# A change to a kernel

A Trainium2 kernel in raw Bass. Each change is traced through the code before it is run; then its result is given, and at the end why.

## The inputs

From the reference program:

~~~python
D_MODEL = 1024
BATCH = 1
SEQ = 128
DEPTH = 1
DEC_BATCH = 1
DEC_SEQ = 512
PAST_LEN = 128
GRID_W = 64
CHUNK = 128
GMLP_WIDTH = 1024
GMLP_GROUPS = 8
GMLP_GROUP_DIM = GMLP_WIDTH // GMLP_GROUPS
SSD_INNER = 2 * D_MODEL
SSD_HEADDIM = 64
SSD_HEADS = SSD_INNER // SSD_HEADDIM
SSD_GROUPS = 4
SSD_HPG = SSD_HEADS // SSD_GROUPS
SSD_STATE = 128
SSD_CONV = 5
SSD_CONV_CH = SSD_INNER + 2 * SSD_GROUPS * SSD_STATE
N_EXPERTS = 16
N_EXPERT_GROUPS = 4
EXPERTS_PER_GROUP = N_EXPERTS // N_EXPERT_GROUPS
TOP_K = 2
D_EXPERT = 512
N_MOD = 6
EPS = 1e-6
IN_PROJ_DIM = 2 * D_MODEL + 2 * GMLP_WIDTH + SSD_INNER + SSD_CONV_CH + 2 * SSD_HEADS
IN_SPLITS = (
    D_MODEL,
    2 * D_MODEL,
    2 * D_MODEL + GMLP_WIDTH,
    2 * D_MODEL + 2 * GMLP_WIDTH,
    2 * D_MODEL + 2 * GMLP_WIDTH + SSD_INNER,
    2 * D_MODEL + 2 * GMLP_WIDTH + SSD_INNER + SSD_CONV_CH,
    2 * D_MODEL + 2 * GMLP_WIDTH + SSD_INNER + SSD_CONV_CH + SSD_HEADS,
)
~~~

The reference program's inputs, by name, type and shape:

~~~text
x_prompt: float32 [1, 128, 1024]
x_sample: float32 [1, 512, 1024]
state_ssd: float32 [1, 1, 2, 32, 64, 128]
c: float32 [1, 1024]
c_ctx: float32 [1024]
w_mod: float32 [1, 1024, 6144]
b_mod: float32 [1, 6144]
norm1_w: float32 [1, 1024]
w_in: float32 [1, 1024, 9280]
gmlp_norm_w: float32 [1, 1024]
gmlp_ws: float32 [1, 8, 128, 128]
gmlp_bs: float32 [1, 8, 128]
conv_w: float32 [1, 5, 3072]
conv_b: float32 [1, 3072]
dt_bias: float32 [1, 2, 32]
a_log: float32 [1, 2, 32]
d_skip: float32 [1, 32]
ssd_norm_w: float32 [1, 2048]
w_branch_a: float32 [1, 1024, 1024]
w_branch_b: float32 [1, 2048, 1024]
w_out: float32 [1, 1024, 1024]
norm2_w: float32 [1, 1024]
router_w: float32 [1024, 16]
router_bias: float32 [16]
w_gate_e: float32 [1, 16, 1024, 512]
w_up_e: float32 [1, 16, 1024, 512]
w_down_e: float32 [1, 16, 512, 1024]
final_norm_w: float32 [1024]
~~~

## The kernel

This version passes the check below. Parts that the changes do not touch are left out, as marked.

~~~python
import concourse.bass as bass
from concourse import mybir
from contextlib import ExitStack
F32 = mybir.dt.float32
F32R = mybir.dt.float32r
BF16 = mybir.dt.bfloat16
I32 = mybir.dt.int32
U32 = mybir.dt.uint32
ALU = mybir.AluOpType
ACT = mybir.ActivationFunctionType
AX = mybir.AxisListType
P = 128
D = 1024
KD = D // P
NC = 5
T = NC * P
LAT = T - P
HALF = T // 2
G = 4
HPG = 8
HEADS = G * HPG
HD = 64
GW = HPG * HD
INNER = G * GW
KI = INNER // P
NE = 16
# ... lines 27 to 32 left out
NMB = 26
BIG = 1.0e30
O_H = 0
O_X = 10240
O_BC = 20480
O_TMP = 28160
O_MG = 33280
O_RAW = 38400
O_HL = 42496
O_K = 50688
# ... lines 43 to 45 left out
class Kit:
# ... lines 47 to 51 left out
        self.ps = ctx.enter_context(nc.psum_tensor("banks", [P, 8, 512], F32))
    def sem(self, name):
        self.sems.append(self.nc.alloc_semaphore(name=name))
        return self.sems[-1]
# ... lines 56 to 64 left out
    def at(self, off, *dims):
        n = 1
        for d in dims:
            n *= d
        first = max(o for o in REGIONS if o <= off)
        end = min(o for o in REGIONS + (ARENA,) if o >= off + n)
        t = self.placed(f"words_{first}_{end}", first, end - first, F32)
        return self.shaped(t[:, off - first:off - first + n], dims)
    def rnd(self, off, *dims):
        n = 1
        for d in dims:
            n *= d
        return self.shaped(self.placed(f"rounded_{off}_{n}", off, n, F32R)[:, :], dims)
# ... lines 78 to 83 left out
    def const(self, name, n=P):
        return self.at(O_K, KOFF["end"])[:, KOFF[name]:KOFF[name] + n]
class Chain:
    def __init__(self, eng, sem):
        self.eng, self.sem, self.n = eng, sem, 0
# ... lines 89 to 106 left out
class Section(Weights):
# ... lines 108 to 123 left out
    def split_hi(self, act, i):
# ... lines 125 to 128 left out
        self.nc.scalar.activation(self.hi[:, i % 2, :], self.raw[:, i % 2, :],
                                  ACT.Copy).then_inc(self.hi_ready, 1)
    def split_lo(self, dve, i):
# ... lines 132 to 135 left out
        self.nc.vector.tensor_tensor(self.lo[:, i % 2, :], self.raw[:, i % 2, :],
                                     self.hi[:, i % 2, :].bitcast(F32), ALU.subtract).then_inc(self.lo_ready, 1)
# ... lines 138 to 150 left out
        last = nc.tensor.matmul(out, lhs[1](k), rhs[0](k), start=False, stop=(k == nk - 1))
# ... lines 152 to 154 left out
        last = split3(nc, out(h), [lambda k, x=x: x[:, k, t * P:(t + 1) * P] for x in w],
                      [lambda k, x=x: x[:, k, h * HALF:(h + 1) * HALF] for x in moving], nk)
    return last
def token_part(nc, w, c, half, stationary, out):
    for k in range(4):
        kk = 4 * half + k
        rows = [x[:, kk, c * P:(c + 1) * P] for x in stationary]
        nc.tensor.matmul(out, rows[0], w[0][:, k, :], start=(kk == 0), stop=False)
        nc.tensor.matmul(out, rows[0], w[1][:, k, :], start=False, stop=False)
        last = nc.tensor.matmul(out, rows[1], w[0][:, k, :], start=False, stop=(kk == KD - 1))
# ... lines 165 to 169 left out
def stage_gmlp(kit, stream, io, scr):
    nc, ps = kit.nc, kit.ps
# ... lines 172 to 181 left out
    AS = kit.at(O_TMP + 4136, 2, KD, 2)
# ... lines 183 to 187 left out
    ident, sel = kit.const("ident"), kit.const("sel", 2)
# ... lines 189 to 214 left out
    with nc.Block() as block:
        @block.sync
        def _(sp):
# ... lines 218 to 220 left out
            sp.dma_start(kit.at(O_K, KOFF["end"]), io["consts"]).then_inc(s_k, 16)
# ... lines 222 to 237 left out
        def _(pool):
# ... lines 239 to 242 left out
            rows = [(scr["xs"], b) for b in range(NMB + 1)] + [(scr["ys"], b) for b in range(NE, NMB)]
            for dst, b in rows:
                pool.dma_start(dst[b * P:(b + 1) * P, :].rearrange("p (a d) -> p a d", a=2),
                               zero.unsqueeze(1).broadcast_to([P, 2, 512])).then_inc(s_zo, 16)
            pool.wait_ge(s_zo, 16 * len(rows))
        @block.tensor
        def _(pe):
# ... lines 250 to 276 left out
            def first_tile(k):
# ... lines 278 to 282 left out
                for c in range(NC):
                    rows = [v[:, k, c * P:(c + 1) * P] for v in ht]
# ... lines 285 to 340 left out
        def _(act):
# ... lines 342 to 355 left out
            for j in range(4):
                act.wait_ge(s_row, j + 1)
                nc.scalar.activation(row[:, j * 512:(j + 1) * 512], ps[:, RB[j], :], ACT.Copy).then_inc(s_part, 1)
            w.split_hi(act, 0)
            for k in range(KD):
# ... lines 361 to 365 left out
                for st, src, cols in ((0, first, slice(0, P)), (1, rest, slice(P, T))):
                    nc.scalar.activation(xfull[:, k % 2, cols], src, ACT.Identity, scale=AS[:, 1, k, st:st + 1],
                                         bias=AS[:, 0, k, st:st + 1]).then_inc(s_full, 1)
# ... lines 369 to 400 left out
            for g in range(KD):
# ... lines 402 to 407 left out
                nc.scalar.activation(ya_hi[:, g, :], full[:, g % 2, :], ACT.Copy).then_inc(s_split, 1)
        @block.vector
        def _(dve):
# ... lines 411 to 426 left out
            bias = lambda q: bcol[:, q, :].unsqueeze(2).broadcast_to([P, KD, 2])
            nc.vector.tensor_tensor(AS[:, 1, :, :], v[:, 1, :, :], bias(1), ALU.add).then_inc(s_cols, 1)
            nc.vector.tensor_tensor(AS[:, 0, :, :], v[:, 0, :, :], bias(0), ALU.add).then_inc(s_cols, 1)
# ... lines 430 to 434 left out
            for k in range(KD):
# ... lines 436 to 438 left out
                nc.vector.tensor_tensor(lo[:, k, :], xfull[:, k % 2, :], hi[:, k, :].bitcast(F32),
                                        ALU.subtract).then_inc(s_hsplit, 1)
# ... lines 441 to 457 left out
            for g in range(KD):
# ... lines 459 to 470 left out
                nc.vector.tensor_tensor(ya_lo[:, g, :], f, ya_hi[:, g, :].bitcast(F32), ALU.subtract).then_inc(s_n, 1)
# ... lines 472 to 504 left out
def stage_conv(kit, stream, io):
    nc, ps = kit.nc, kit.ps
# ... lines 507 to 510 left out
    X, Bt = kit.at(O_X, NC, INNER), kit.at(O_BC + 5120, NC, G * P)
    BCT = kit.at(O_BC, 2 * G, T)
    ht = [kit.rnd(o, KD, T) for o in (O_H, O_H + 5120)]
    ident = kit.const("ident")
# ... lines 515 to 520 left out
    bias = kit.at(O_BC + 1536, 1)[0:64]
# ... lines 522 to 524 left out
    DT, A = kit.at(O_TMP + 4480, NC, 64), kit.at(O_TMP + 4800, NC, 64)
    d_in, d_hl, d_pe, d_act, d_dve = (kit.sem("d_" + x) for x in ("in", "split", "pe", "act", "dve"))
    DT_STEPS = 16
    with nc.Block() as block:
        @block.sync
        def _(sp):
            sp.dma_start(raw, io["w_dt"]).then_inc(d_in, 16)
            sp.dma_start(bias, io["dt_bias"]).then_inc(d_in, 16)
# ... lines 533 to 538 left out
        def _(pe):
            def turn(i):
                for t in range(2):
# ... lines 542 to 547 left out
                    for c in range(NC):
                        o = ps[:, 4 + 2 * t + c // 4, (c % 4) * P:(c % 4 + 1) * P]
                        last = nc.tensor.transpose(o, dest(tile)[:, c * P:(c + 1) * P], ident)
# ... lines 551 to 558 left out
            for c in range(NC):
                last = nc.tensor.transpose(ps[:, 2, c * 64:(c + 1) * 64], dtT[:, c * P:(c + 1) * P], ident[0:64, 0:64])
# ... lines 561 to 576 left out
        def _(act):
            act.wait_ge(d_in, 48)
            nc.scalar.activation(whi, raw, ACT.Copy).then_inc(d_hl, 1)
            act.wait_ge(d_pe, 1)
            nc.scalar.activation(dtT.rearrange("p (h n) -> p h n", h=2), ps[0:64, 0:2, 0:HALF], ACT.Identity,
                                 bias=bias).then_inc(d_act, 1)
            act.wait_ge(d_pe, 2)
            nc.scalar.activation(dx, ps[:, 2, 0:320], ACT.Copy).then_inc(d_act, 1)
            nc.scalar.activation(e, ps[:, 2, 0:320], ACT.Abs).then_inc(d_act, 1)
            act.wait_ge(d_act, 3)
            nc.scalar.activation(e, e, ACT.Exp, scale=-1.0).then_inc(d_act, 1)
            nc.scalar.activation(alog, alog, ACT.Exp).then_inc(d_act, 1)
            act.wait_ge(s_in, 32)
            act.wait_ge(s_pad, 3)
            def take_turned(i):
                for t in range(2):
# ... lines 593 to 596 left out
                    src = ps[:, 4 + 2 * t:6 + 2 * t, :].rearrange("p a b -> p (a b)")[:, 0:T].rearrange("p (c n) -> p c n", c=NC)
                    d = X[:, :, tile * P:(tile + 1) * P] if tile < 16 else Bt[:, :, (tile - 16) * P:(tile - 15) * P]
                    nc.scalar.activation(d, src, ACT.Copy).then_inc(s_x, 1)
            for i in range(n):
                if w.exists(i + 1):
                    w.split_hi(act, i + 1)
                for t in range(2):
# ... lines 604 to 606 left out
                    for a, b, o in ((0, P, 2), (P, HALF, 4)):
                        nc.scalar.activation(pre[:, t, a + o:b + o], ps[:, 2 * t, a:b], ACT.Copy).then_inc(s_pre, 1)
                    nc.scalar.activation(pre[:, t, HALF + 4:T + 4], ps[:, 2 * t + 1, 0:HALF], ACT.Copy).then_inc(s_pre, 1)
                if i:
                    take_turned(i - 1)
                for t in range(2):
# ... lines 613 to 616 left out
                    for a, b, o in ((0, P, 0), (P, T, 2)):
                        nc.scalar.activation(dest(tile)[:, a:b], acc[:, t, a + o:b + o], ACT.Silu,
                                             bias=cb[:, tile:tile + 1]).then_inc(s_silu, 1)
            take_turned(n - 1)
        @block.vector
        def _(dve):
            ch = Chain(dve, d_dve)
            dve.wait_ge(d_hl, 1)
            nc.vector.tensor_tensor(wlo, raw, whi.bitcast(F32), ALU.subtract).then_inc(d_hl, 1)
# ... lines 626 to 642 left out
            dt = DT.rearrange("p c h -> p (c h)")
            ch.step(nc.vector.scalar_tensor_tensor(out=dt, in0=q, scalar=2.0, in1=r, op0=ALU.mult, op1=ALU.add))
            ch.sync()
            ch.step(nc.vector.scalar_tensor_tensor(out=A, in0=DT, scalar=-1.0,
                                                   in1=alog.unsqueeze(1).broadcast_to([P, NC, 64]),
# ... lines 648 to 653 left out
            for i in range(n):
                if w.exists(i + 1):
                    w.split_lo(dve, i + 1)
                for t in range(2):
# ... lines 658 to 661 left out
                    for k in range(TAPS):
                        src, tap = pre[:, t, k:k + W0 - 4], cw[:, tile, k:k + 1]
                        if k == 0:
                            nc.vector.tensor_scalar(acc[:, t, :], src, tap, None, ALU.mult).then_inc(s_cv, 1)
                        else:
                            dve.wait_ge(s_cv, TAPS * tile + k)
                            nc.vector.scalar_tensor_tensor(out=acc[:, t, :], in0=src, scalar=tap, in1=acc[:, t, :],
                                                           op0=ALU.mult, op1=ALU.add).then_inc(s_cv, 1)
def stage_gates(kit, stream, scr):
    nc, ps = kit.nc, kit.ps
    zs = kit.at(O_TMP, NC, 512)
    gs = kit.at(O_TMP + NC * 512, 2, T)
    ht = [kit.rnd(o, KD, T) for o in (O_H, O_H + 5120)]
# ... lines 675 to 737 left out
                for t in range(2):
                    pool.wait_ge(s_sig, 2 * i + t + 1)
                    pool.dma_start(scr["gb"][2 * i + t], gs[:, t, :]).then_inc(s_gout[t], 16)
            for c in range(NC):
                pool.wait_ge(s_out[c], 8 * nz)
            for t in range(2):
                pool.wait_ge(s_gout[t], 16 * ng)
def stage_ssd(kit, io, scr, out):
# ... lines 746 to 758 stand in the diff
    OF = kit.at(O_TMP + 1792, 2, 2, 256)
    YK = kit.at(O_TMP + 2816, 2, 256)
# ... lines 761 to 790 stand in the diff
    states = ctx_states + fwd + bwd
    NX, NF = len(ctx_states), len(ctx_states) + len(fwd)
    bank_of = lambda x: 7 if x >= NF or x % 2 else 6
    hb = lambda c: (hB0, hB1)[(4 - c) % 2]
    x_at = {}
    for x, (d, c, g) in enumerate(bwd):
        x_at[subs.index((c, g, 0))] = NF + x
    cols = lambda g: slice(g * GW, (g + 1) * GW)
    heads4 = lambda g, q: slice(g * HPG + 4 * q, g * HPG + 4 * q + 4)
    byhead = lambda v, n: v.rearrange("p (h n) -> p h n", h=n)
    def weigh(eng, ops, x):
        d, c, g = states[x]
        if x >= 2:
            eng.wait_ge(state_product, x - 1)
        ops.tensor_tensor(byhead(XD[:, x % 2, :], HPG), byhead(X[:, c, cols(g)], HPG),
                          DD[:, d, c, g * HPG:(g + 1) * HPG].unsqueeze(2).broadcast_to([P, HPG, HD]),
                          ALU.mult).then_inc(rows_weighed[x % 2], 1)
    NP = 3 * D // P
    early = {x: i for i, x in enumerate(range(3, NF, 4))}
    EARLY = len(early)
    at_sub = {}
    for i in range(NP - EARLY):
        at_sub[i * NS // (NP - EARLY)] = EARLY + i
    with nc.Block() as block:
        @block.sync
        def _(sp):
# ... lines 817 to 824 left out
            sp.dma_start(hF[:, 0, :], io["state_t"][0]).then_inc(states_loaded, 16)
            sp.dma_start(hB0, io["state_t"][1]).then_inc(states_loaded, 16)
            sp.dma_start(DSK, io["d_skip"].partition_broadcast(P)).then_inc(states_loaded, 16)
            for x, (d, c, g) in enumerate(ctx_states):
                sp.wait_ge(context_state, x + 1)
                sp.dma_start(out["state"][d, cols(g), :].rearrange("(q p) n -> p q n", p=P),
                             SO[:, x % 2, :].rearrange("p (q n) -> p q n", q=4)).then_inc(state_stored[x % 2], 16)
            for i in range(NP):
                if i + 2 < NP:
                    load_piece(i + 2)
                sp.wait_ge(mod_taken, i + 1)
                sp.dma_start(scr["mod"][:, P * i:P * (i + 1)], MR[0:2, i % 2, :]).then_inc(mod_stored[i % 2], 16)
            for j in range(2):
                sp.wait_ge(state_stored[j], 16 * NX // 2)
# ... lines 839 to 877 stand in the diff
                d, c, g = states[x]
                pe.wait_ge(rows_weighed[x % 2], x // 2 + 1)
                if x >= NF:
                    pe.wait_ge(state_carried, x - NX)
                elif x >= NX + 2:
                    pe.wait_ge(state_carried, x - NX - 1)
                elif x >= 2:
                    pe.wait_ge(context_state, x - 1)
                b, bt = bank_of(x), Bt[:, c, g * P:(g + 1) * P]
                if x < NX:
                    for q in range(4):
                        last = nc.tensor.matmul(ps[:, b, q * P:(q + 1) * P], XD[:, x % 2, q * P:(q + 1) * P], bt,
                                                start=True, stop=True)
                else:
                    last = nc.tensor.matmul(ps[:, b, :], bt, XD[:, x % 2, :], start=True, stop=True)
# ... lines 893 to 906 stand in the diff
                        pe.wait_ge(cb_masked, 2 * (gi - 1))
                    pe.wait_ge(mod_taken, EARLY + sum(i < j - 1 for i in at_sub))
                    nc.tensor.matmul(ps[:, 4, (gi % 2) * P:(gi % 2 + 1) * P], BT[:, g, c * P:(c + 1) * P],
                                     CT[:, g, c * P:(c + 1) * P], start=True, stop=True).then_inc(cb_done, 1)
            def modulate(i, masked=0):
                pe.wait_ge(mod_weights[i % 2], 32 * (i // 2 + 1))
                if i:
                    pe.wait_ge(mod_taken, i)
                if masked:
                    pe.wait_ge(cb_masked, 2 * masked)
                o = ps[0:2, 4, 256 + (i % 2) * P:256 + (i % 2 + 1) * P]
                for k in range(KD):
                    nc.tensor.matmul(o, sc.rearrange("p (k s) -> p k s", s=2)[:, k, :], WM[:, i % 2, k * P:(k + 1) * P],
                                     start=(k == 0), stop=False)
                nc.tensor.matmul(o, kit.const("one")[0:1, 0:2], BM[0:1, i % 2, :], start=False, stop=True).then_inc(mod_done, 1)
            for n, (mask, d) in enumerate(sums):
                o = ps[:, n // 3, (n % 3) * 160:(n % 3 + 1) * 160]
                last = nc.tensor.matmul(o, mask, A[:, :, 32 * d:32 * d + 32], start=True, stop=True)
            last.then_inc(sums_done, 1)
            pe.wait_ge(cond_silu, 1)
            for x in range(NF):
# ... lines 928 to 934 stand in the diff
                    prepare(j + 1)
                if j in x_at:
                    state(x_at[j])
# ... lines 938 to 944 stand in the diff
                if c:
                    pe.wait_ge(state_carried, NF - NX + 4 * (4 - c))
# ... lines 947 to 965 stand in the diff
            for x in range(NX):
                act.wait_ge(state_product, x + 1)
# ... lines 968 to 1007 stand in the diff
            def carry(x):
                d, c, g = states[x]
                if d == 0:
                    src, dst = hF[:, c - 1, cols(g)], hF[:, c, cols(g)]
                else:
                    src, dst = hb(c)[:, cols(g)], hb(c - 1)[:, cols(g)]
                    dve.wait_ge(y_done, 8 * (4 - c))
                dec = EX[:, 3 * d + 2, c, g * HPG:(g + 1) * HPG].unsqueeze(2).broadcast_to([P, HPG, HD])
                n = x - NX
                nc.vector.tensor_tensor(byhead(HT_[:, x % 2, :], HPG), byhead(src, HPG), dec, ALU.mult).then_inc(scales_done, 1)
                dve.wait_ge(scales_done, 3 + n)
                dve.wait_ge(state_product, x + 1)
                nc.vector.tensor_tensor(dst, HT_[:, x % 2, :], ps[:, bank_of(x), :], ALU.add).then_inc(state_carried, 1)
# ... lines 1021 to 1025 left out
            dve.wait_ge(scales_done, 2)
# ... lines 1027 to 1030 left out
                    take_modulation(early[x])
            weigh(dve, nc.vector, NX + 1)
            dve.wait_ge(states_loaded, 48)
            for x in range(NX, NF):
                if x >= NX + 4:
                    dve.wait_ge(state_carried, x - NX - 3)
                carry(x)
                if x % 2 and x + 2 < NF:
                    weigh(dve, nc.vector, x + 2)
                if x in early:
                    take_modulation(early[x])
# ... lines 1042 to 1091 stand in the diff
                    take_modulation(at_sub[j])
                if j in x_at:
                    x = x_at[j]
                    dve.wait_ge(state_carried, x - NX - 3)
                    carry(x)
            take_y(NS - 1)
def stage_norm_y(kit, stream, io, scr):
    nc, ps = kit.nc, kit.ps
    X = kit.at(O_X, NC, INNER)
    Z = [kit.at(O_HL + o, INNER) for o in (UNIT, 3 * UNIT)]
    hi, lo = kit.rnd(O_H, KI, T), kit.rnd(O_BC, KI, T)
    nw, ssq, rr = kit.at(O_TMP + 2560, KI), kit.at(O_TMP + 2580, NC * G), kit.at(O_TMP + 2600, NC * G)
    sq = kit.at(O_TMP + 2656, GW)
    ident = kit.const("ident")
# ... lines 1106 to 1110 left out
    with nc.Block() as block:
# ... lines 1112 to 1122 left out
        def _(pool):
            pool.wait_ge(s_y, 1)
            for c in range(1, NC):
                pool.wait_ge(s_z[c % 2], 16 * (c // 2 + 1))
                nc.gpsimd.tensor_tensor(X[:, c, :], X[:, c, :], Z[c % 2], ALU.mult).then_inc(s_y, 1)
        @block.tensor
        def _(pe):
            for c in range(NC):
                for g in range(G):
# ... lines 1132 to 1134 left out
                    for q in range(4):
                        k = 4 * g + q
                        last = nc.tensor.transpose(ps[:, bank(c, g), q * P:(q + 1) * P], X[:, c, k * P:(k + 1) * P], ident)
                    last.then_inc(s_tr, 1)
        @block.scalar
        def _(act):
            def squares(c):
                act.wait_ge(s_y, c + 1)
                for g in range(G):
                    if c or g:
                        act.wait_ge(s_sq, G * c + g)
                    nc.scalar.activation(sq, X[:, c, g * GW:(g + 1) * GW], ACT.Square,
# ... lines 1147 to 1153 left out
            for c in range(NC):
                if c + 1 < NC:
                    squares(c + 1)
                for g in range(G):
                    act.wait_ge(s_tr, G * c + g + 1)
                    for q in range(4):
                        k = 4 * g + q
                        nc.scalar.activation(hi[:, k, c * P:(c + 1) * P], ps[:, bank(c, g), q * P:(q + 1) * P],
                                             ACT.Copy, scale=nw[:, k:k + 1]).then_inc(s_hi, 1)
# ... lines 1163 to 1166 left out
        def _(dve):
            def mean(c):
                sl = slice(c * G, (c + 1) * G)
                dve.wait_ge(s_sq, G * (c + 1))
                nc.vector.tensor_scalar(ssq[:, sl], ssq[:, sl], 1.0 / GW, EPS, ALU.mult, ALU.add).then_inc(s_ms, 1)
                dve.wait_ge(s_ms, 2 * c + 1)
                nc.vector.reciprocal(rr[:, sl], ssq[:, sl]).then_inc(s_ms, 1)
            def scale(c):
                dve.wait_ge(s_root, c + 1)
                for g in range(G):
                    v = X[:, c, g * GW:(g + 1) * GW]
                    nc.vector.tensor_scalar(v, v, rr[:, c * G + g:c * G + g + 1], None, ALU.mult).then_inc(s_r, 1)
            dve.wait_ge(s_z[0], 16)
            nc.vector.tensor_tensor(X[:, 0, :], X[:, 0, :], Z[0], ALU.mult).then_inc(s_y, 1)
            mean(0)
            scale(0)
            for c in range(NC):
                if c + 1 < NC:
                    mean(c + 1)
                for g in range(G):
                    dve.wait_ge(s_hi, KI * c + 4 * g + 4)
                    for q in range(4):
                        k, src = 4 * g + q, slice(c * P, (c + 1) * P)
                        nc.vector.scalar_tensor_tensor(out=lo[:, k, src], in0=ps[:, bank(c, g), q * P:(q + 1) * P],
                                                       scalar=nw[:, k:k + 1], in1=hi[:, k, src].bitcast(F32),
                                                       op0=ALU.mult, op1=ALU.subtract).then_inc(s_lo, 1)
                    if g == 1 and c + 1 < NC:
                        scale(c + 1)
            w.split_lo(dve, 0)
def stage_branch_b(kit, stream, scr):
    nc = kit.nc
    y = [kit.rnd(o, KI, T) for o in (O_H, O_BC)]
    MG = kit.at(O_MG, KD, T)
    hi, lo = kit.rnd(O_X, KD, T), kit.rnd(O_X + 5120, KD, T)
    gate, v = kit.at(O_TMP + 2560, 2, T), kit.at(O_TMP + 3840, 2, T)
# ... lines 1202 to 1204 left out
    with nc.Block() as block:
# ... lines 1206 to 1220 left out
        def _(act):
            for i in range(8):
# ... lines 1223 to 1225 left out
                nc.scalar.activation(hi[:, i, :], v[:, i % 2, :], ACT.Copy).then_inc(s_hi, 1)
        @block.vector
        def _(dve):
            for i in range(8):
# ... lines 1230 to 1237 left out
                nc.vector.tensor_tensor(lo[:, i, :], v[:, i % 2, :], hi[:, i, :].bitcast(F32), ALU.subtract).then_inc(s_lo, 1)
                dve.wait_ge(s_lo, i + 1)
T_G2, T_FN, T_RT = O_TMP, O_TMP + 2048, O_TMP + 3072
class Routing:
    def __init__(self, kit):
# ... lines 1243 to 1245 left out
        self.bias = kit.at(T_RT + 64, NE)
        self.work = T_RT + 64 + NE
def stage_out(kit, stream, io, scr, ex):
    nc, ps = kit.nc, kit.ps
    x2, h2 = kit.at(O_H, NC, D), kit.at(O_H + 5120, NC, D)
    merged = [kit.rnd(o, KD, T) for o in (O_X, O_X + 5120)]
# ... lines 1252 to 1259 left out
    ident = kit.const("ident")
    w = stream.section(4)
    (s_in, s_x, s_pe, s_x2, s_p, s_a2, s_sq, s_rt, s_ms, s_h2, s_tr, s_ht, s_rr, s_sc) = (
        kit.sem("o_" + v) for v in ("in", "x", "chunk", "x2", "product", "scale", "squares", "root", "mean", "h2",
                                    "turned", "ht", "router", "scores"))
    with nc.Block() as block:
        @block.sync
        def _(sp):
            sp.dma_start(x2, scr["xp"].rearrange("(c p) d -> p c d", p=P)).then_inc(s_x, 16)
            for q, dst in enumerate((G1, S2, A2)):
                for st in range(2):
                    sp.dma_start(dst[:, st, :], scr["mod"][st:st + 1, q * D:(q + 1) * D].partition_broadcast(P)).then_inc(s_in, 16)
            sp.dma_start(N2, io["norm2"].partition_broadcast(P)).then_inc(s_in, 16)
            sp.dma_start(FN, io["fnorm"].partition_broadcast(P)).then_inc(s_in, 16)
            sp.dma_start(Routing(kit).bias, io["router_b"].partition_broadcast(P)).then_inc(s_in, 16)
# ... lines 1275 to 1322 left out
        def _(act):
            for i in range(3):
                w.split_hi(act, i + 1)
            def take_turned(c):
# ... lines 1327 to 1329 left out
                nc.scalar.activation(hT[:, c % 2, :, :].rearrange("p k n -> p (k n)"),
                                     ps[:, 5:7, :].rearrange("p a b -> p (a b)"), ACT.Copy).then_inc(s_ht, 1)
# ... lines 1332 to 1381 left out
def stage_route(kit, io, scr, ex):
    nc, ps = kit.nc, kit.ps
# ... lines 1384 to 1386 left out
    at = [r.work]
# ... lines 1388 to 1418 left out
    with nc.Block() as block:
# ... lines 1420 to 1440 left out
        def _(act):
# ... lines 1442 to 1445 left out
            for h in range(2):
                act.wait_ge(s_mod, (h + 1) * NP // 2)
                nc.scalar.activation(MR[0:2, h * 512:(h + 1) * 512], ps[0:2, 2 + h, :], ACT.Copy).then_inc(s_row, 1)
        @block.vector
        def _(dve):
            ch = Chain(dve, s_v)
            tt = nc.vector.tensor_tensor
# ... lines 1453 to 1461 left out
            do(nc.vector.tensor_copy(ltb, kit.const("lt")))
# ... lines 1463 to 1496 left out
            src, dst = ext, ca
            for sh in (1, 2, 4, 8):
                do(nc.vector.tensor_copy(dst[:, 0:sh], src[:, 0:sh]))
                do(tt(dst[:, sh:NE], src[:, sh:NE], src[:, 0:NE - sh], ALU.add))
                src, dst = dst, (cb if dst is ca else ca)
# ... lines 1502 to 1566 left out
class Experts:
    def __init__(self, kit):
        self.kit, self.nc = kit, kit.nc
        self.raw = [kit.at(O_RAW + UNIT * q, UNIT) for q in range(6)]
        self.rows = O_X + 6 * UNIT
# ... lines 1572 to 1575 left out
    def source(self, io, e, q):
        w = io[("wg", "wu", "wd")[q // 2]]
        src = w[e] if isinstance(e, int) else w[bass.ds(e, 1)].rearrange("a p d -> (a p) d")
# ... lines 1579 to 1589 left out
    def split_hi(self, act, u, j, q, free=None):
# ... lines 1591 to 1595 left out
        self.nc.scalar.activation(self.hi[:, q % 3, :], self.raw[q], ACT.Copy).then_inc(self.hi_ready, 1)
    def split_lo(self, dve, u, j, q, free=None, hi_ready=None, ops=None):
# ... lines 1598 to 1603 left out
        (ops or self.nc.vector).tensor_tensor(self.lo[:, q % 3, :], self.raw[q], self.hi[:, q % 3, :].bitcast(F32),
                                     ALU.subtract).then_inc(self.lo_ready, 1)
def stage_experts(kit, io, scr, ex):
    nc, ps = kit.nc, kit.ps
# ... lines 1608 to 1612 left out
    ident = kit.const("ident")
# ... lines 1614 to 1623 left out
    after = lambda u, j: (1, j) if u == 0 else (0, j.plus(1))
    before = lambda u, j: (1, j.plus(-1)) if u == 0 else (0, j)
    count = lambda u, j, more=0: j.times(2, u + 1 + more)
    zero = Pair(None, 0)
    with nc.Block() as block:
# ... lines 1629 to 1747 left out
        def _(act):
            n = inner(act)
            last_pair = Pair(n, 1)
            def take_rows(u, j):
# ... lines 1752 to 1754 left out
                nc.scalar.activation(HB[0].rearrange("p k n -> p (k n)"), ps[:, 6:8, :].rearrange("p a b -> p (a b)"),
                                     ACT.Copy).then_inc(rows_hi, 1)
# ... lines 1757 to 1761 left out
            def take_product(u, j):
# ... lines 1763 to 1765 left out
                nc.scalar.activation(AT_[0].rearrange("p k n -> p (k n)"), ps[:, 6, :], ACT.Copy).then_inc(product_hi, 1)
# ... lines 1767 to 1800 left out
        def _(dve):
            n = inner(dve)
            last_pair = Pair(n, 1)
            tt = nc.vector.tensor_tensor
# ... lines 1805 to 1848 left out
def stage_combine(kit, scr, out):
# ... lines 1850 to 1860 left out
    with nc.Block() as block:
# ... lines 1862 to 1912 left out
        def _(sp):
            for c in range(NC):
                sp.wait_ge(s_n, c + 1)
                dst = out["y_prompt"] if c == 0 else out["y_sample"][(c - 1) * P:c * P, :]
# ... lines 1917 to 1924 left out
        kit, scr = Kit(nc, ctx), scratch(nc)
# ... lines 1926 to 2011 left out
~~~

## The check

Each version is built for the chip and then run in the instruction-level simulator with its race detector on. The run must end, and the outputs must be finite and agree with the reference within bounds. A version can fail by a data race, a semaphore race, a deadlock, NaN or inf, wrong values, a read of memory that it has not written, or a refusal by the build. The simulator fills memory that was never written with NaN and refuses most reads of bytes that still belong to an earlier tile.

## Change 1, to the kernel above

~~~diff
--- before.py
+++ after.py
@@ -746,13 +746,11 @@
     nc, ps = kit.nc, kit.ps
     hF, hB0 = kit.at(O_H, 4, INNER), kit.at(O_H + 4 * INNER, INNER)
     hB1 = kit.at(O_HL, INNER)
-    RH, RL = kit.rnd(O_HL + 2048, 4, 512), kit.rnd(O_HL + 4096, 4, 512)
-    GX, TT = (kit.at(O_HL + 6144 + 1024 * j, 2, 512) for j in range(2))
-    M = GX
-    SO = TT
+    E = kit.at(O_HL + 2048, 6, 512)
+    XT = kit.at(O_HL + 5120, 6, 256)
+    SO = kit.at(O_HL + 6656, 2, 512)
     XD = kit.at(O_K + 848, 2, 512)
-    gtr, ltr = kit.rnd(O_K + 1872, P), kit.rnd(O_K + 2000, P)
-    AH = kit.rnd(O_TMP + 3360, NC, 64)
+    NCS = kit.at(O_TMP + 3360, 2, NC, 32)
     EX = kit.at(O_TMP, 6, NC, 32)
     DD = kit.at(O_TMP + 960, 2, NC, 32)
     CB = kit.at(O_TMP + 1280, 2, 2, P)
@@ -761,30 +759,28 @@
     DSK = kit.at(O_TMP + 3328, 32)
     HT_ = kit.at(O_RAW, 2, 512)
     V1 = kit.at(O_RAW + 1024, 2, 256)
+    V2 = kit.at(O_K + 1872, 256)
     WM, BM, MR = kit.at(O_RAW + 1536, 2, 1024), kit.at(O_RAW + 3584, 2, P), kit.at(O_RAW + 3840, 2, P)
     cond, sc = kit.at(O_TMP + 4384, 16), kit.at(O_TMP + 4400, 16)
     DT, A = kit.at(O_TMP + 4480, NC, 64), kit.at(O_TMP + 4800, NC, 64)
     X, Bt = kit.at(O_X, NC, INNER), kit.at(O_BC + 5120, NC, G * P)
     BT, CT = kit.at(O_BC, G, T), kit.at(O_BC + 2560, G, T)
     sums = [(kit.const(m), d) for m, d in (("le", 0), ("gt", 0), ("one", 0), ("ge", 1), ("lt", 1), ("one", 1))]
-    le, ge, gt, lt = (kit.const(m) for m in ("le", "ge", "gt", "lt"))
-    names = ("states_loaded", "sums_done", "exps_done", "scales_done", "low_decays", "seg_done", "seg_exp",
-             "upper_scaled", "cb_done", "cb_masked", "both_scaled", "matrix_ready", "y_done", "skip_ready",
-             "y_steps", "state_product", "state_carried", "context_state")
-    (states_loaded, sums_done, exps_done, scales_done, low_decays, seg_done, seg_exp, upper_scaled,
-     cb_done, cb_masked, both_scaled, matrix_ready, y_done, skip_ready, y_steps, state_product,
-     state_carried, context_state) = (
-        kit.sem("s_" + x) for x in names)
+    le, ge = kit.const("le"), kit.const("ge")
+    names = ("states_loaded", "sums_done", "exps_done", "scales_done", "sums_spread", "decays_done", "rows_timed",
+             "cb_done", "cb_masked", "matrix_ready", "off_done", "off_scaled", "y_done", "skip_ready", "y_steps", "rest_ready", "state_product",
+             "state_carried", "context_state")
+    (states_loaded, sums_done, exps_done, scales_done, sums_spread, decays_done, rows_timed,
+     cb_done, cb_masked, matrix_ready, off_done, off_scaled, y_done, skip_ready, y_steps, rest_ready, state_product,
+     state_carried, context_state) = (kit.sem("s_" + x) for x in names)
     state_stored = [kit.sem(f"s_state_stored{j}") for j in range(2)]
     y_whole = kit.sem("y_whole")
     rows_weighed = [kit.sem(f"s_weighed{j}") for j in range(2)]
-    a_split, high_decays = kit.sem("s_a_split"), kit.sem("s_r_high")
     cond_loaded, cond_silu, mod_done, mod_taken = (kit.sem("s_" + x) for x in ("cond", "cond_silu", "mod", "mod_row"))
     mod_weights, mod_stored = ([kit.sem(f"s_{x}{j}") for j in range(2)] for x in ("mod_weights", "mod_stored"))
     chunks = [4, 3, 2, 1, 0]
     subs = [(c, g, q) for c in chunks for g in range(G) for q in range(2)]
     NS, NL = len(subs), 32
-    ev = lambda j: 5 * j if j <= NL else 5 * NL + 2 * (j - NL)
     ctx_states = [(d, 0, g) for d in range(2) for g in range(G)]
     fwd = [(0, c, g) for c in (1, 2, 3) for g in range(G)]
     bwd = [(1, c, g) for c in (4, 3, 2) for g in range(G)]
@@ -839,39 +835,43 @@
                 sp.wait_ge(mod_stored[j], 16 * NP // 2)
         @block.gpsimd
         def _(pool):
-            def decays(j):
+            def time_rows(j):
                 c, g, q = subs[j]
-                if j >= 2:
-                    pool.wait_ge(seg_done, j - 1)
-                for d, mask in ((0, le), (1, ge)):
-                    hs = heads4(g, q)
-                    av = A[:, c, 32 * d + hs.start:32 * d + hs.stop]
-                    nc.gpsimd.tensor_tensor(byhead(RL[:, 2 * d + j % 2, :], 4), av.unsqueeze(2).broadcast_to([P, 4, P]),
-                                            mask.unsqueeze(1).broadcast_to([P, 4, P]), ALU.mult).then_inc(low_decays, 1)
+                if j >= 3:
+                    pool.wait_ge(y_done, j - 2)
+                hs = heads4(g, q).start
+                rows = byhead(X[:, c, g * GW + q * 256:g * GW + (q + 1) * 256], 4)
+                dt = DT[:, c, :].rearrange("p (d h) -> p d h", d=2)[:, :, hs:hs + 4]
+                nc.gpsimd.tensor_tensor(XT[:, 2 * (j % 3):2 * (j % 3) + 2, :].rearrange("p d (h n) -> p d h n", h=4),
+                                        rows.unsqueeze(1).broadcast_to([P, 2, 4, HD]),
+                                        dt.unsqueeze(3).broadcast_to([P, 2, 4, HD]), ALU.mult).then_inc(rows_timed, 1)
             def finish_y(j):
                 c, g, q = subs[j]
-                pool.wait_ge(y_steps, ev(j + 1))
-                nc.gpsimd.tensor_tensor(X[:, c, g * GW + q * 256:g * GW + (q + 1) * 256], V1[:, j % 2, :],
-                                        OF[:, j % 2, 1, :], ALU.add).then_inc(y_whole, 1)
+                pool.wait_ge(off_scaled, j + 1)
+                pool.wait_ge(skip_ready, j + 1)
+                nc.gpsimd.tensor_tensor(V2, YK[:, j % 2, :], OF[:, j % 2, 1, :], ALU.add).then_inc(rest_ready, 1)
+                pool.wait_ge(y_steps, j + 1)
+                pool.wait_ge(rest_ready, j + 1)
+                nc.gpsimd.tensor_tensor(X[:, c, g * GW + q * 256:g * GW + (q + 1) * 256], V1[:, j % 2, :], V2,
+                                        ALU.add).then_inc(y_whole, 1)
             pool.wait_ge(scales_done, 2)
-            pool.wait_ge(a_split, 4)
             for x in range(0, NF, 2):
                 weigh(pool, nc.gpsimd, x)
-            decays(0)
-            decays(1)
+            time_rows(0)
+            time_rows(1)
             pool.wait_ge(states_loaded, 48)
             for j, (c, g, q) in enumerate(subs):
-                if j + 2 < NS:
-                    decays(j + 2)
                 if j in x_at:
                     weigh(pool, nc.gpsimd, x_at[j])
-                if j >= 2:
-                    pool.wait_ge(y_steps, ev(j - 1))
+                if j >= NL + 2:
+                    pool.wait_ge(y_steps, j - 1)
                 nc.gpsimd.tensor_tensor(byhead(YK[:, j % 2, :], 4), byhead(X[:, c, g * GW + q * 256:g * GW + (q + 1) * 256], 4),
                                         DSK[:, heads4(g, q)].unsqueeze(2).broadcast_to([P, 4, HD]),
                                         ALU.mult).then_inc(skip_ready, 1)
-                if 2 <= j < NL + 2:
-                    finish_y(j - 2)
+                if j + 2 < NS:
+                    time_rows(j + 2)
+                if 1 <= j < NL + 1:
+                    finish_y(j - 1)
         @block.tensor
         def _(pe):
             def state(x):
@@ -893,14 +893,14 @@
                 last.then_inc(state_product, 1)
             def prepare(j):
                 c, g, q = subs[j]
-                pe.wait_ge(low_decays, 2 * j + 2)
-                if j >= 2:
-                    pe.wait_ge(seg_exp, j - 1)
-                pe.wait_ge(high_decays, 8 * (j + 1))
-                for n, (mask, R) in enumerate(((gtr, RH[:, j % 2, :]), (gtr, RL[:, j % 2, :]),
-                                               (ltr, RH[:, 2 + j % 2, :]), (ltr, RL[:, 2 + j % 2, :]))):
-                    last = nc.tensor.matmul(ps[:, j % 2, :], mask, R, start=(n == 0), stop=(n == 3))
-                last.then_inc(seg_done, 1)
+                for d, mask in ((0, le), (1, ge)):
+                    if j:
+                        pe.wait_ge(decays_done, 8 * j - 4 + 4 * d)
+                    for h in range(4):
+                        n = 32 * d + heads4(g, q).start + h
+                        last = nc.tensor.matmul(ps[:, d, h * P:(h + 1) * P], A[:, c, n:n + 1].broadcast_to([P, P]), mask,
+                                                start=True, stop=True)
+                    last.then_inc(sums_spread, 1)
                 if q == 0:
                     gi = j // 2
                     if gi >= 2:
@@ -928,7 +928,7 @@
                 state(x)
                 if x in early:
                     modulate(early[x])
-            pe.wait_ge(exps_done, 2)
+            pe.wait_ge(exps_done, 4)
             prepare(0)
             for j, (c, g, q) in enumerate(subs):
                 if j + 1 < NS:
@@ -938,7 +938,7 @@
                 if j in at_sub:
                     modulate(at_sub[j], min((j + 1) // 2, NS // 2 - 1) + 1)
                 if j >= 2:
-                    pe.wait_ge(y_steps, ev(j - 1))
+                    pe.wait_ge(y_steps, j - 1)
                 elif j == 0:
                     pe.wait_ge(states_loaded, 48)
                     pe.wait_ge(state_carried, NF - NX)
@@ -947,19 +947,24 @@
                     ct = CT[:, g, c * P:(c + 1) * P]
                     w4 = slice(g * GW + q * 256, g * GW + (q + 1) * 256)
                     nc.tensor.matmul(ps[:, 5 + j % 2, 0:256], ct, hF[:, c - 1, w4], start=True, stop=True)
-                    nc.tensor.matmul(ps[:, 5 + j % 2, 256:512], ct, hb(c)[:, w4], start=True, stop=True)
-                pe.wait_ge(matrix_ready, j + 1)
+                    nc.tensor.matmul(ps[:, 5 + j % 2, 256:512], ct, hb(c)[:, w4], start=True, stop=True).then_inc(off_done, 1)
+                pe.wait_ge(rows_timed, j + 1)
+                pe.wait_ge(matrix_ready, 2 * j + 2)
                 for h in range(4):
-                    x0 = g * GW + q * 256 + (h // 2) * P
-                    last = nc.tensor.matmul(ps[:, 2 + j % 2, h * P:(h + 1) * P], M[:, j % 2, h * P:(h + 1) * P],
-                                            X[:, c, x0:x0 + P], start=True, stop=True)
+                    o = ps[:, 2 + j % 2, h * HD:(h + 1) * HD]
+                    for d in range(2):
+                        b = 2 * (j % 3) + d
+                        last = nc.tensor.matmul(o, E[:, b, h * P:(h + 1) * P], XT[:, b, h * HD:(h + 1) * HD],
+                                                start=(d == 0), stop=(d == 1))
                 last.then_inc(y_done, 1)
         @block.scalar
         def _(act):
             act.wait_ge(cond_loaded, 16)
             nc.scalar.activation(sc, cond, ACT.Silu).then_inc(cond_silu, 1)
-            nc.scalar.activation(AH, A, ACT.Copy).then_inc(a_split, 1)
             act.wait_ge(sums_done, 1)
+            for n in range(2):
+                nc.scalar.activation(NCS[:, n, :, :].rearrange("p c h -> p (c h)"), ps[:, n, 0:160],
+                                     ACT.Copy, scale=-1.0).then_inc(exps_done, 1)
             for n in range(2):
                 nc.scalar.activation(EX[:, 3 * n:3 * n + 3, :, :].rearrange("p a b c -> p (a b c)"), ps[:, n, 0:480],
                                      ACT.Exp).then_inc(exps_done, 1)
@@ -968,40 +973,20 @@
                 if x >= 2:
                     act.wait_ge(state_stored[x % 2], 16 * (x // 2))
                 nc.scalar.activation(SO[:, x % 2, :], ps[:, bank_of(x), :], ACT.Copy).then_inc(context_state, 1)
-            def decays(j):
-                c, g, q = subs[j]
-                if j >= 2:
-                    act.wait_ge(seg_done, j - 1)
-                for d, mask in ((0, le), (1, ge)):
+            for j, (c, g, q) in enumerate(subs):
+                if j >= 3:
+                    act.wait_ge(y_done, j - 2)
+                for d in range(2):
+                    act.wait_ge(sums_spread, 2 * j + d + 1)
                     for h in range(4):
-                        hs = 32 * d + heads4(g, q).start + h
-                        nc.scalar.activation(RH[:, 2 * d + j % 2, h * P:(h + 1) * P], mask, ACT.Copy,
-                                             scale=AH[:, c, hs:hs + 1].bitcast(F32)).then_inc(high_decays, 1)
-            act.wait_ge(a_split, 1)
-            decays(0)
-            decays(1)
+                        n = heads4(g, q).start + h
+                        nc.scalar.activation(E[:, 2 * (j % 3) + d, h * P:(h + 1) * P], ps[:, d, h * P:(h + 1) * P], ACT.Exp,
+                                             bias=NCS[:, d, c, n:n + 1]).then_inc(decays_done, 1)
             for j in range(2):
                 act.wait_ge(state_stored[j], 16 * NX // 2)
-            for j, (c, g, q) in enumerate(subs):
-                act.wait_ge(seg_done, j + 1)
-                if j >= 2:
-                    act.wait_ge(y_done, j - 1)
-                nc.scalar.activation(GX[:, j % 2, :], ps[:, j % 2, :], ACT.Exp).then_inc(seg_exp, 1)
-                act.wait_ge(cb_masked, 2 * (j // 2) + 2)
-                for h in range(4):
-                    dt = DT[:, c, g * HPG + 4 * q + h:g * HPG + 4 * q + h + 1]
-                    nc.scalar.activation(TT[:, j % 2, h * P:(h + 1) * P], CB[:, (j // 2) % 2, 0, :], ACT.Copy,
-                                         scale=dt).then_inc(upper_scaled, 1)
-                if j + 2 < NS:
-                    decays(j + 2)
         @block.vector
         def _(dve):
-            nc.vector.tensor_copy(gtr, gt).then_inc(a_split, 1)
-            nc.vector.tensor_copy(ltr, lt).then_inc(a_split, 1)
-            dve.wait_ge(sums_done, 1)
-            dve.wait_ge(a_split, 3)
-            nc.vector.tensor_tensor(A, A, AH.bitcast(F32), ALU.subtract).then_inc(a_split, 1)
-            dve.wait_ge(exps_done, 2)
+            dve.wait_ge(exps_done, 4)
             for d in range(2):
                 nc.vector.tensor_tensor(DD[:, d, :, :], DT[:, :, 32 * d:32 * d + 32], EX[:, 3 * d + 1, :, :],
                                         ALU.mult).then_inc(scales_done, 1)
@@ -1042,50 +1027,41 @@
             def masks(gi):
                 dve.wait_ge(cb_done, gi + 1)
                 src = ps[:, 4, (gi % 2) * P:(gi % 2 + 1) * P]
-                if gi >= 2:
-                    dve.wait_ge(upper_scaled, 8 * (gi - 1))
-                    dve.wait_ge(both_scaled, 8 * (gi - 1))
                 nc.vector.tensor_tensor(CB[:, gi % 2, 0, :], src, le, ALU.mult).then_inc(cb_masked, 1)
                 nc.vector.tensor_tensor(CB[:, gi % 2, 1, :], src, ge, ALU.mult).then_inc(cb_masked, 1)
+            def scale_off(j):
+                c, g, q = subs[j]
+                if j >= 2:
+                    dve.wait_ge(y_whole, j - 1)
+                dve.wait_ge(off_done, j + 1)
+                scale = EX.rearrange("p (d a) c h -> p d a c h", d=2)[:, :, 0, c, heads4(g, q)]
+                nc.vector.tensor_tensor(OF[:, j % 2, :, :].rearrange("p d (h n) -> p d h n", h=4),
+                                        ps[:, 5 + j % 2, :].rearrange("p (d h n) -> p d h n", d=2, h=4),
+                                        scale.unsqueeze(3).broadcast_to([P, 2, 4, HD]), ALU.mult).then_inc(off_scaled, 1)
             def take_y(j):
                 c, g, q = subs[j]
-                w4 = slice(g * GW + q * 256, g * GW + (q + 1) * 256)
-                v = ps[:, 2 + j % 2, :].rearrange("p (a n) -> p a n", a=2)
-                n = ev(j)
                 dve.wait_ge(y_done, j + 1)
-                dve.wait_ge(skip_ready, j + 1)
-                dst = V1[:, j % 2, :] if c else X[:, c, w4]
-                if c and j >= 2:
-                    dve.wait_ge(y_whole, j - 1)
+                v = ps[:, 2 + j % 2, 0:256]
                 if c:
-                    for d in range(2):
-                        nc.vector.tensor_tensor(byhead(OF[:, j % 2, d, :], 4), byhead(ps[:, 5 + j % 2, 256 * d:256 * d + 256], 4),
-                                                EX[:, 3 * d, c, heads4(g, q)].unsqueeze(2).broadcast_to([P, 4, HD]),
-                                                ALU.mult).then_inc(y_steps, 1)
-                for e in range(2):
-                    o = e * (P + HD)
-                    nc.vector.tensor_tensor(dst.rearrange("p (a e n) -> p a e n", a=2, e=2)[:, :, e, :], v[:, :, o:o + HD],
-                                            YK[:, j % 2, :].rearrange("p (a e n) -> p a e n", a=2, e=2)[:, :, e, :],
+                    dve.wait_ge(off_scaled, j + 1)
+                    nc.vector.tensor_tensor(V1[:, j % 2, :], v, OF[:, j % 2, 0, :], ALU.add).then_inc(y_steps, 1)
+                else:
+                    dve.wait_ge(skip_ready, j + 1)
+                    nc.vector.tensor_tensor(X[:, c, g * GW + q * 256:g * GW + (q + 1) * 256], v, YK[:, j % 2, :],
                                             ALU.add).then_inc(y_steps, 1)
-                if c:
-                    dve.wait_ge(y_steps, n + 4)
-                    nc.vector.tensor_tensor(dst, dst, OF[:, j % 2, 0, :], ALU.add).then_inc(y_steps, 1)
             masks(0)
             for j, (c, g, q) in enumerate(subs):
                 if j % 2 and j + 1 < NS:
                     masks((j + 1) // 2)
-                dve.wait_ge(upper_scaled, 4 * j + 4)
                 dve.wait_ge(cb_masked, 2 * (j // 2) + 2)
-                for h in range(4):
-                    dt = DT[:, c, 32 + g * HPG + 4 * q + h:32 + g * HPG + 4 * q + h + 1]
-                    tt = TT[:, j % 2, h * P:(h + 1) * P]
-                    nc.vector.scalar_tensor_tensor(out=tt, in0=CB[:, (j // 2) % 2, 1, :], scalar=dt, in1=tt,
-                                                   op0=ALU.mult, op1=ALU.add).then_inc(both_scaled, 1)
-                dve.wait_ge(both_scaled, 4 * j + 4)
-                dve.wait_ge(seg_exp, j + 1)
-                if j >= 2:
-                    dve.wait_ge(y_done, j - 1)
-                nc.vector.tensor_tensor(M[:, j % 2, :], TT[:, j % 2, :], GX[:, j % 2, :], ALU.mult).then_inc(matrix_ready, 1)
+                for d in range(2):
+                    dve.wait_ge(decays_done, 8 * j + 4 * d + 4)
+                    e = E[:, 2 * (j % 3) + d, :].rearrange("p (h t) -> p h t", h=4)
+                    nc.vector.scalar_tensor_tensor(out=e, in0=e, scalar=1.0,
+                                                   in1=CB[:, (j // 2) % 2, d, :].unsqueeze(1).broadcast_to([P, 4, P]),
+                                                   op0=ALU.min, op1=ALU.mult).then_inc(matrix_ready, 1)
+                if c:
+                    scale_off(j)
                 if j:
                     take_y(j - 1)
                 if j in at_sub:
~~~

### Trace

1. Hunks in order.
 - Buffers: `RH`, `RL`, `GX`, `TT`, `M`, `gtr`, `ltr`, `AH` go. `E`, `XT`, `SO` stand in O_HL, `NCS` replaces `AH`, and `V2` stands on the old `gtr`/`ltr` words.
 - Names: semaphores are renamed, and `ev` goes.
 - Pool: `decays` becomes `time_rows`, `finish_y` has two adds, the loop is reordered.
 - PE: `prepare` writes banks 0 and 1, one per direction. The off matmuls gain `off_done`. The y matmuls use 64 columns and two directions.
 - ACT: `NCS` is written, and eight `Exp` per tile write `E`.
 - DVE: the split of A goes; `masks` loses its waits on `upper_scaled` and `both_scaled`; `scale_off` is new; `take_y` is one add; the matrix is made in place in `E`.

2. Space, in words from O_HL. hB1 is 0–2048, E 2048–5120, XT 5120–6656, SO 6656–7680, and the region ends at 50688−42496 = 8192. NCS is 2·5·32 = 320 words, 3360–3680 in O_TMP, below `cond` at 4384. V2 is O_K+1872 to 2128, where XD ends and ltr ended. `at` also bounds V2 by ARENA, whose value is left out. No printed line shows an overlap.

3. Is the decay formula right? `prepare` has lhsT = A[k] broadcast over columns and rhs = mask, so out[s,t] = sum over k of A[k]·mask[k,t], the same on every partition s. NCS is −sum of mask[k,s]·A[k], from ps[:, n, 0:160]; `sums` puts le/d=0 first in bank 0 and ge/d=1 first in bank 1. The bias gives exp(cs[t]−cs[s]). Forward this is the sum over s<k≤t, and backward over t≤k<s, as the gt·le and lt·ge products gave. The head indices agree: A uses 32d+head, NCS uses [d, c, head].

4. What about the masked half? There the exponent is positive and can reach inf. `op0=ALU.min` with 1.0 makes it 1, and the masked CB is 0, so the product is 0 rather than NaN. On the kept half the value is at most 1 apart from rounding. An inf can be held in E for a while; the input range is left out, and the stated check concerns the outputs. This stays a small risk. Cancellation of fp32 cumulative sums costs little at plausible sizes.

5. Is A still intact? The subtraction that turned A into its low part is gone, so `prepare` reads full A. `alog` and DT come from an earlier block.

6. Start-up. ACT: sums_done 1, two NCS copies, two EX exps, so exps_done reaches 4. PE waits 4 before `prepare(0)` overwrites banks 0 and 1. DVE waits 4 before reading EX. ACT's own read of NCS as bias follows sums_spread ≥ 1, which follows PE's wait of 4. That closes the same-engine read after write.

7. Banks 0/1. Tile j, d=0 waits decays_done 8j−4: tile j−1's first four exps. d=1 waits 8j: all eight. For j=1 these are 4 and 8; for j=39, 308 and 312. ACT waits sums_spread 2j+d+1. No bank is shared at once, and each counter has one incrementing engine.

8. E slots. ACT at tile 3 waits y_done 1, so PE has finished tile 0, whose matrices DVE had finished. DVE waits decays_done 8j+4d+4; PE waits matrix_ready 2j+2. At j=39: ACT y_done 37, DVE 316 and 320, PE 80. All counts are reachable.

9. XT. `time_rows(3)` waits y_done 1, same reasoning. Shape [P,2,4,64] has three free dims, which the Trainium skill's page on VectorE operands gives for a tensor_tensor ("three 3-D patterns"). DT's 64 columns split as (d h), then hs:hs+4. XT[b, h·64] matches PE's rhs with b = 2(j%3)+d. The operands are SBUF only, legal on Pool.

10. y matmuls: for each head, start then stop consecutively in 64 columns. The next head's start clears the bank's bits but not data, and the previous head's pair is complete, so no sum is lost. The off matmuls each use start and stop on disjoint columns.

11. Banks 2/3 and 5/6. PE waits y_steps j−1, now one per tile, so take_y(j−2) is done, and it sits behind scale_off(j−2). Bank 6 was used by even early states; the j=0 wait for state_carried 12 covers them. Later states use bank 7.

12. OF and V1. scale_off(j) waits y_whole j−1, so Pool finished tile j−2. take_y(j) comes later on DVE, so V1 is covered as well. take_y waits off_scaled j+1 for its own engine's OF. At tiles 32 and up neither buffer is used.

13. YK. At iteration j, finish_y(j−2) ran in iteration j−1 and waited rest_ready j−1, so YK[j%2] has been read. Tiles 32 and 33 reuse slots of 30 and 31 likewise. From 34 Pool waits y_steps j−1 for DVE's read. finish_y runs for j=1..32, tiles 0..31.

14. V2 has one slot. Its reader, the X add of tile j, and the write for tile j+1 are both Pool work with no semaphore between them. Does that race? Both are elementwise over the same partitions, and the skill's GPSIMD page says each core finishes its share of N before starting N+1; the stale-read warning concerns partitions of another core. The read after write waits rest_ready.

15. X. Pool writes X of tile j only after its own YK and XT reads, and after weigh(x_at) at that group's q=0 iteration. For c=0 DVE writes X after y_done j+1 (hence rows_timed) and skip_ready j+1.

16. CB without upper_scaled/both_scaled. ACT no longer reads it. At odd j `masks` overwrites the group last read by tile j−2; iteration j−1 ran take_y(j−2), which waited y_done j−1, behind that tile's matrix_ready. Bank 4: before cb(gi), PE had waited tile 2gi−2's matrix, hence masks(gi−1). The modulation waits are unchanged.

17. Deadlock at a middle trip, j=9. PE prepare(10) needs ACT tile 9, which needs y_done 7. The modulate of iteration 10 needs masks, which DVE runs first in iteration 9. Then y_steps 8 comes from DVE iteration 8. DVE scale_off(9) needs y_whole 8, Pool iteration 8, which needs y_steps 8 and off_scaled 8. Pool's time_rows(10) in that iteration needs y_done 8. No cycle. At j=0, scale_off needs off_done 1, which needs only ACT's tile 0 and the loaded and carried states.

18. scale_off: EX[3d, c, heads] as [P,2,4] broadcast by 64; the PSUM source splits 2·4·64 = 512. One PSUM input, legal on DVE.

19. SO no longer shares bytes with E or XT, so ACT's state_stored waits may stand last.

20. Weighing: no printed line yields a fault. The riskiest new access is the in-place E matrix with unbounded exps, closed by `op0=ALU.min, op1=ALU.mult` against masked CB. Next is the single V2, closed by Pool order and `rest_ready`. The forecast is a pass, with leftover risk in inf on the way and in ARENA.

Verdict before the run: it passes the check (chance of passing: 80 in 100).

### Result

The version produced NaN or inf.

~~~text
NonfiniteError: dt.float32@banks_set+384:[[4096, 128], [1, 128]]_acted has 2855 nonfinite elements, 17.425537109375%
~~~

## Trying a fix

Step 4 found this fault and dismissed it. The message's `banks_set+384` is bank 0, h=3, so d=0 in ACT's `Exp`; 2855 of its 128·128 results are nonfinite. The clamp must come before `Exp`, since DVE's `ALU.min` comes after the refused result.

~~~diff
--- before.py
+++ after.py
@@ -896,5 +896,5 @@
                 for d, mask in ((0, le), (1, ge)):
                     if j:
-                        pe.wait_ge(decays_done, 8 * j - 4 + 4 * d)
+                        pe.wait_ge(decays_done, 10 * j - 5 + 5 * d)
                     for h in range(4):
                         n = 32 * d + heads4(g, q).start + h
@@ -965,5 +965,5 @@
             for n in range(2):
                 nc.scalar.activation(NCS[:, n, :, :].rearrange("p c h -> p (c h)"), ps[:, n, 0:160],
-                                     ACT.Copy, scale=-1.0).then_inc(exps_done, 1)
+                                     ACT.Copy).then_inc(exps_done, 1)
             for n in range(2):
                 nc.scalar.activation(EX[:, 3 * n:3 * n + 3, :, :].rearrange("p a b c -> p (a b c)"), ps[:, n, 0:480],
@@ -981,6 +981,9 @@
                     for h in range(4):
                         n = heads4(g, q).start + h
-                        nc.scalar.activation(E[:, 2 * (j % 3) + d, h * P:(h + 1) * P], ps[:, d, h * P:(h + 1) * P], ACT.Exp,
-                                             bias=NCS[:, d, c, n:n + 1]).then_inc(decays_done, 1)
+                        nc.scalar.activation(E[:, 2 * (j % 3) + d, h * P:(h + 1) * P], ps[:, d, h * P:(h + 1) * P], ACT.Relu,
+                                             scale=-1.0, bias=NCS[:, d, c, n:n + 1]).then_inc(decays_done, 1)
+                    act.wait_ge(decays_done, 10 * j + 5 * d + 4)
+                    nc.scalar.activation(E[:, 2 * (j % 3) + d, :], E[:, 2 * (j % 3) + d, :], ACT.Exp,
+                                         scale=-1.0).then_inc(decays_done, 1)
             for j in range(2):
                 act.wait_ge(state_stored[j], 16 * NX // 2)
@@ -1056,5 +1059,5 @@
                 dve.wait_ge(cb_masked, 2 * (j // 2) + 2)
                 for d in range(2):
-                    dve.wait_ge(decays_done, 8 * j + 4 * d + 4)
+                    dve.wait_ge(decays_done, 10 * j + 5 * d + 5)
                     e = E[:, 2 * (j % 3) + d, :].rearrange("p (h t) -> p h t", h=4)
                     nc.vector.scalar_tensor_tensor(out=e, in0=e, scalar=1.0,
~~~

`NCS` now holds the positive sum, so `Relu` gives max(cs[s]−cs[t], 0) and the negated `Exp` lies between 0 and 1; the kept half is unchanged. Each direction adds five to `decays_done`: DVE ends at 400, PE at 390, and ACT waits for its four `Relu` results before the in-place `Exp`. Remaining risks are rounding in differences of large sums, and Pool's single `V2`, ordered only by its queue. A pass is likely. Chance of passing: 82 in 100.

The patched version failed with a data race.

~~~text
RaceCondition: Single-core race (core 0)
WRITE(words_50688_52992_59) without proper synchronization with prior op READ(words_50688_52992_59) which is Pool instruction #90, but this WRITE is only synchronized with Pool instructions through #89.
Prior Instruction I-5597 :  PL TensorTensor wait:S[s_rest_ready]>=1 out=[dt.float32@words_10240_20480_55_set+8192:[[10240, 128], [1, 256]]] in=[dt.float32@words_38400_42496_49_set+1024:[[4096, 128], [1, 256]], dt.float32@words_50688_52992_59_set+1872:[[2304, 128], [1, 256]]] op=AluOpType.add  update:S[y_whole]++1
Current Instruction I-5605 :  PL TensorTensor wait:S[s_skip_ready]>=2 out=[dt.float32@words_50688_52992_59_set+1872:[[2304, 128], [1, 256]]] in=[dt.float32@words_28160_33280_56_set+3072:[[5120, 128], [1, 256]], dt.float32@words_28160_33280_56_set+2560:[[5120, 128], [1, 256]]] op=AluOpType.add  update:S[s_rest_ready]++1
~~~

### A second try, on top of the first

The nonfinite fault is gone; the run passes the first `Exp` tiles and shows a race that it hid. Prior I-5597 is tile 0's second add in `finish_y`: it reads `V2` at +1872 and raises `y_whole`. Current I-5605 is tile 1's first add: it writes `V2` after `skip_ready` 2. Pool's waits reach only #89, the first add, through `rest_ready` 1; nothing waits for #90. The change gave `V2` one slot and set this off; step 14 trusted queue order. Before tile j overwrites `V2`, Pool must see `y_whole` at j, the adds of tiles 0 to j−1. A second slot would only delay the reuse. The other Pool reuses have completed waits: `YK` through `rest_ready` or `y_steps`, `XT` through `y_done`, `XD` through `state_product`.

~~~diff
--- before.py
+++ after.py
@@ -849,4 +849,6 @@
                 c, g, q = subs[j]
                 pool.wait_ge(off_scaled, j + 1)
+                if j:
+                    pool.wait_ge(y_whole, j)
                 pool.wait_ge(skip_ready, j + 1)
                 nc.gpsimd.tensor_tensor(V2, YK[:, j % 2, :], OF[:, j % 2, 1, :], ALU.add).then_inc(rest_ready, 1)
~~~

Tile 1's write of `V2` now follows `y_whole` 1, which I-5597 raises, and every later tile does likewise up to count 31. The counter is raised only by earlier Pool adds whose own waits do not depend on the new one, so no cycle arises. The remaining risk is a fault later in the stage, since the run stopped at tile 1: another same-engine reuse, or wrong values from rounding in the sums. Chance of passing: 82 in 100.

The patched version passed the check.

The run confirms that the two patches together pass; the patched version was not run on a chip. They remove both refusals, at the price of a `Relu` pass and a completed wait on Pool. The last patch likely only quiets the check: both adds cover all 128 partitions, and by the Trainium skill's GPSIMD page a core finishes its share of one Pool instruction before it starts the next, so on a chip each core would read its part of `V2` before it overwrites it. `ALU.min` is now redundant. "nothing waits for #90" is too wide: `scale_off(2)` waits for `y_whole` 1. "would only delay the reuse" is false: two slots would be ordered by `off_scaled`, given space elsewhere.

## Why change 1 failed

The simulator refuses a nonfinite activation result, whatever later removes it. Its race detector also wants a completed wait or an explicit drain between a Pool read and the next Pool write of the same words. Before the change A was multiplied by `le` or `ge` ahead of the `gtr`/`ltr` matmuls, and `finish_y` made one add with no `V2`. On a chip, `ALU.min` would turn +inf into 1, and 1 times the 0 of the masked CB is 0, so likely only the checker objects to it.

The trace in hindsight. Step 4 reached the place: "the exponent is positive and can reach inf", then "An inf can be held in E for a while". It assumed that only outputs are tested. The check does say that the outputs must be finite, but its list of failures names "NaN or inf" apart from "wrong values" and without that limit, so an intermediate inf should have been weighed as a failure in its own right.

It also left the size open because the input range is not printed. The shape of the code pointed to the danger: up to 127 terms of A are summed unclamped, and a finite value times the masked CB's 0 is 0 anyway, so on the discarded half `ALU.min` with 1.0 is needed only against inf. Step 20 ranked the right access as riskiest, but closed it with an instruction that runs after the `Exp`.

Step 14 asked the right question about `V2` and answered it from how the cores work, where the check asks for a completed wait. Following the waits would have decided it: `finish_y(j)` waits for `off_scaled` j+1, and `scale_off(j)` waits for `y_whole` j−1, which covers tile j−2 but not tile j−1. With one slot, tile j−1 is the reader that counts. Step 20 repeats the error where it closes `V2` by Pool order. In step 17, "needs only" is too narrow: in iteration 0 PE also runs `state(x_at[0])` and `modulate(at_sub[0], 1)` before the off matmuls, though neither waits for `scale_off`. The counts in steps 6 to 8, 12, 13 and 16 recount correctly.

To carry over. When a change turns a masked decay into exp of a difference of cumulative sums, check the sign of the exponent on the discarded half. A clamp or mask applied after the `Exp` does not help where the simulator checks the activation result itself. For a reused scratch buffer, whatever its number of slots, look for a completed wait, a chain of them through other engines, or an explicit drain, from the last reader of a slot to its next write, on the same engine too.
